# A change to a kernel

A Trainium2 kernel in Tile. Each change is traced through the code before it is run; then its result is given, and at the end why.

## The inputs

From the reference program:

~~~python
D_MODEL = 2048
BATCH = 1
SEQ = 256
DEPTH = 1
DEC_BATCH = 8
DEC_SEQ = 8
PAST_LEN = 2048
PAGE_SIZE = 128
MIX_WIDTH = D_MODEL
LRU_WIDTH = MIX_WIDTH // 2
LRU_BLOCKS = 8
LRU_BLOCK = LRU_WIDTH // LRU_BLOCKS
CONV_WIDTH = 4
LRU_C = 8.0
RWKV_WIDTH = MIX_WIDTH - LRU_WIDTH
RWKV_HEAD = 64
RWKV_HEADS = RWKV_WIDTH // RWKV_HEAD
DECAY_LORA = 64
A_LORA = 64
G_LORA = 160
SHIFT_WIDTH = 3 * RWKV_WIDTH + DECAY_LORA + A_LORA + G_LORA
P_TOTAL = 2 * LRU_WIDTH + SHIFT_WIDTH
RWKV_SPLITS = [RWKV_WIDTH, 2 * RWKV_WIDTH, 3 * RWKV_WIDTH,
               3 * RWKV_WIDTH + DECAY_LORA, 3 * RWKV_WIDTH + DECAY_LORA + A_LORA]
DECAY_SCALE = math.exp(-0.5)
N_MEM = 256
X_HEADS = 4
X_HEAD_DIM = D_MODEL // X_HEADS
D_FF = 4 * D_MODEL
LN_EPS = 1e-5
GN_EPS = 64e-5
ALPHA = (2 * DEPTH) ** 0.25
BETA = (8 * DEPTH) ** -0.25
kernel_name = "hymba_rglru_rwkv7_memxattn_step"
~~~

The reference program's inputs, by name, type and shape:

~~~text
x_prompt: float32 [1, 256, 2048]
x_sample: float32 [8, 8, 2048]
mem_prompt: float32 [1, 256, 2048]
cache_mem_k: float32 [1, 8, 256, 4, 512]
cache_mem_v: float32 [1, 8, 256, 4, 512]
state_lru_h: float32 [1, 8, 1024]
state_lru_conv: float32 [1, 8, 3, 1024]
state_rwkv_S: float32 [1, 8, 16, 64, 64]
state_rwkv_shift: float32 [1, 8, 3360]
w_in: float32 [1, 2048, 5408]
lru_conv_w: float32 [1, 4, 1024]
lru_conv_b: float32 [1, 1024]
lru_wa: float32 [1, 8, 128, 128]
lru_ba: float32 [1, 1024]
lru_wx: float32 [1, 8, 128, 128]
lru_bx: float32 [1, 1024]
lru_L: float32 [1, 1024]
rwkv_mu: float32 [1, 3360]
rwkv_w0: float32 [1, 1024]
rwkv_w_up: float32 [1, 64, 1024]
rwkv_a0: float32 [1, 1024]
rwkv_a_up: float32 [1, 64, 1024]
rwkv_g_up: float32 [1, 160, 1024]
rwkv_k_k: float32 [1, 1024]
rwkv_k_a: float32 [1, 1024]
rwkv_r_k: float32 [1, 16, 64]
rwkv_ln_w: float32 [1, 1024]
rwkv_ln_b: float32 [1, 1024]
w_out: float32 [1, 2048, 2048]
ln1_g: float32 [1, 2048]
ln1_b: float32 [1, 2048]
xa_wq: float32 [1, 2048, 2048]
xa_wk: float32 [1, 2048, 2048]
xa_wv: float32 [1, 2048, 2048]
xa_wo: float32 [1, 2048, 2048]
ln2_g: float32 [1, 2048]
ln2_b: float32 [1, 2048]
mlp_w1: float32 [1, 2048, 8192]
mlp_w2: float32 [1, 8192, 2048]
ln3_g: float32 [1, 2048]
ln3_b: float32 [1, 2048]
~~~

## The kernel

This version passes the check below. Parts that the changes do not touch are left out, as marked.

~~~python
import math
from contextlib import ExitStack
import numpy as np
import concourse.bass as bass
import concourse.tile as tile
from concourse import mybir
F32 = mybir.dt.float32
F32R = mybir.dt.float32r
AF = mybir.ActivationFunctionType
ALU = mybir.AluOpType
AX = mybir.AxisListType
PSUM = bass.MemoryType.PSUM
DRAM = bass.MemoryType.DRAM
D = 2048
NTOK = 320
NP = 256
KT = 16
HD = 64
NPAIR = 8
ALPHA = 2.0 ** 0.25
DECAY = math.exp(-0.5)
LN_EPS = 1e-5
GN_EPS = 64e-5
XSCALE = 512 ** -0.5
LRU_C = 8.0
T_CODE = [24, 25, 26]
WIN_TILES = []
# ... lines 28 to 30 left out
def _groups(n, first):
    g, m = [], 0
    while m < n:
        s = first if m == 0 else 1
        g.append((m, s))
        m += s
    return g
G_IN = _groups(len(WIN_TILES), 4)
G_SQ = _groups(16, 4)
G_V = [(0, 4), (4, 4), (8, 4), (12, 4)]
G_WO = [(0, 4), (4, 2)] + [(m, 1) for m in range(6, 16)]
C_ID, C_BO, C_ONE, C_ML, C_MU = 0, 128, 256, 384, 384 + 320
C_BM = C_MU + 256
C_MB = C_BM + 8
C_N = C_MB + 64
def _const_block():
# ... lines 47 to 53 left out
    same = (t[:, None] // 8 == t[None, :] // 8).astype(np.float32)
# ... lines 55 to 57 left out
    c[:, C_ML:C_ML + 320] = np.tile(ml.reshape(64, 320), (2, 1))
    c[:, C_MU:C_MU + 256] = np.tile(mu.reshape(64, 256), (2, 1))
    c[:, C_BM:C_BM + 8] = (p[:, None] % 64 // 8 == np.arange(8)[None, :])
    off = (t[:, None] // 32 == t[None, :] // 32) & (t[:, None] // 16 > t[None, :] // 16)
    c[:, C_MB:C_MB + 64] = np.tile(off, (2, 1))
    return c
VEC = {}
_n = 0
# ... lines 66 to 71 left out
NVEC = _n
DER = {}
# ... lines 74 to 78 left out
NDER = _n
NTMP = 18
NPB = 3
MARGIN = 0.3
KSTEP = 0.0
class Sched:
    def __init__(self):
        self.clock = 0.0
        self.free = {"V": 0.0, "A": 0.0, "G": 0.0}
        self.tasks = []
        self.cur = None
    def account(self, e, op, a, k):
        out = a[0] if a else k["out"]
        n = 1
        for d in out.shape[1:]:
            n *= d
        if e == "T":
            m = a[1].shape[-1]
            if a[1].dtype == F32R:
                c = max(n / 2400.0, 0.107)
            else:
                c = max(m / 128 * 0.214, 4 * n / 2400.0)
                c *= 0.3 if m <= 32 else 0.75 if m <= 64 else 1.0
            self.clock += c
            if self.cur is not None:
                self.cur.t = max(self.cur.t, self.clock + 0.2)
            return
        if e == "V":
            c = 0.06 + 5.5e-3 * n if op == "reciprocal" else 0.12 + 1.06e-3 * n
        elif e == "A":
            c = 0.22 + 0.75e-3 * n
        else:
            c = 0.15 + 2.1e-3 * n
        t = self.clock if self.cur is None else max(self.clock, self.cur.t)
        end = max(self.free[e], t) + c
        self.free[e] = end
        if self.cur is not None:
            self.cur.t = end + 0.1
    def dma(self, t=2.5):
        if self.cur is not None:
            self.cur.t = max(self.clock, self.cur.t) + t
    def add(self, gen, name=None, after=0.0):
        self.tasks.append(Task(gen, name, self.clock + after))
    def alive(self, name):
        return any(t.name == name for t in self.tasks)
    def step(self, task):
        prev, self.cur = self.cur, task
        task.t = max(task.t, self.clock)
        try:
            x = next(task.gen)
            task.pe = x == PE
            if x and x != PE:
                task.t = max(task.t, self.clock) + x
        except StopIteration:
            self.tasks.remove(task)
        self.cur = prev
    def tick(self, budget=2.0):
        c0 = self.clock
        moved = True
        while moved:
            moved = False
            for task in list(self.tasks):
                if task not in self.tasks:
                    continue
                if task.pe:
                    ok = task.t + MARGIN <= self.clock and self.clock - c0 <= budget
                else:
                    ok = task.t <= self.clock + 0.1
                if ok:
                    self.step(task)
                    moved = True
    def drain(self, upto=None):
        while self.tasks and (upto is None or self.alive(upto)):
            t = min(self.tasks, key=lambda t: t.t)
            if t.pe:
                self.clock = max(self.clock, t.t)
            self.step(t)
class Task:
    def __init__(self, gen, name, t):
        self.gen, self.name, self.t, self.pe = gen, name, t, True
PE = "PE"
class Eng:
    def __init__(self, eng, e, sch):
        self._x = (eng, e, sch)
    def __getattr__(self, op):
        eng, e, sch = self._x
        f = getattr(eng, op)
        def call(*a, **k):
            r = f(*a, **k)
            sch.account(e, op, a, k)
            return r
        return call
class Stream:
    def __init__(self, nc, sch, A, V, G, raw, hp, lp, srcs, ahead_load, ahead_conv):
        self.nc, self.sch, self.A, self.V, self.G = nc, sch, A, V, G
        self.raw, self.hp, self.lp = raw, hp, lp
        self.srcs = srcs
        self.al, self.ac = ahead_load, ahead_conv
        self.n_load = self.n_conv = 0
        self.r, self.c = {}, {}
        self.on_pool = lambda k: False
    def load(self):
        k = self.n_load
        t = self.raw.tile([128, 1024], F32, name="wraw")
        self.nc.sync.dma_start(t, self.srcs[k])
        self.r[k] = t
        self.n_load += 1
    def conv(self):
        k = self.n_conv
        t = self.r.pop(k)
        h = self.hp.tile([128, 1024], F32R, name="wh")
        l = self.lp.tile([128, 1024], F32R, name="wl")
        cur, self.sch.cur = self.sch.cur, None
        self.A.copy(h, t)
        if self.on_pool(k):
            self.G.tensor_tensor(l, t, h.bitcast(F32), op=ALU.subtract)
        else:
            self.V.tensor_sub(l, t, h.bitcast(F32))
        self.sch.cur = cur
        self.c[k] = (h, l)
        self.n_conv += 1
    def get(self, i):
        while self.n_load < min(len(self.srcs), i + 1 + self.al):
            self.load()
        while self.n_conv < min(self.n_load, i + 1 + min(i, self.ac)):
            self.conv()
        return self.c.pop(i)
def body(ctx, tc, I, O):
    nc = tc.nc
    ctx.enter_context(tc.manual_schedule())
    sch = Sched()
    V, A, G, T = (Eng(e, n, sch) for e, n in ((nc.vector, "V"), (nc.scalar, "A"), (nc.gpsimd, "G"), (nc.tensor, "T")))
    mult, add, sub, mx = ALU.mult, ALU.add, ALU.subtract, ALU.max
    cst = ctx.enter_context(tc.tile_pool(name="cst", bufs=1))
    up = ctx.enter_context(tc.tile_pool(name="units", bufs=1))
    rawp = ctx.enter_context(tc.tile_pool(name="wraw", bufs=4))
    hp = ctx.enter_context(tc.tile_pool(name="wh", bufs=3))
    lp = ctx.enter_context(tc.tile_pool(name="wl", bufs=3))
    psp = ctx.enter_context(tc.tile_pool(name="ps", bufs=8, space=PSUM))
    drp = ctx.enter_context(tc.tile_pool(name="dr", bufs=1, space=DRAM))
    def ax():
        return psp.tile([128, 512], F32, name="ps")
    K = cst.tile([128, C_N], F32, name="K")
    W = cst.tile([128, NVEC], F32, name="W")
    E = cst.tile([128, NDER], F32, name="E")
# ... lines 224 to 226 left out
    ML = K[:, C_ML:C_ML + 320].rearrange("p (c s) -> p c s", c=5)
    MU = K[:, C_MU:C_MU + 256].rearrange("p (c a t) -> p c a t", c=2, a=2)
    BM = K[:, C_BM:C_BM + 8]
    MB = K[:, C_MB:C_MB + 64]
    def vec(name, i, w=1):
        return W[:, VEC[name] + i:VEC[name] + i + w]
    def der(name, i=0, w=1):
        return E[:, DER[name] + i:DER[name] + i + w]
    sh_out = cst.tile([128, 27, 9], F32, name="sh_out")
    cv_out = cst.tile([128, 8, 9, 3], F32, name="cv_out")
    h_out = cst.tile([128, 8, 9], F32, name="h_out")
    srcs = []
    base = {}
    def reg(key, name, i0, n):
        base[key] = len(srcs)
        srcs.extend(I[name][i0 + i] for i in range(n))
# ... lines 243 to 253 left out
    st = Stream(nc, sch, A, V, G, rawp, hp, lp, srcs, 3, 2)
    def mm_piece(i, p, g, act, N, ps, after=None):
        h, l = st.get(i)
        kpp = 8 // g
        for j in range(kpp):
# ... lines 259 to 268 left out
            if after is not None:
                after(kt)
    def mm_group(first, g, act, N, after=None):
        ps = [ax() for _ in range(g)]
        for p in range(2 * g):
            mm_piece(first + p, p, g, act, N, ps, after)
        return ps
    def linear(name, groups, act, N, epilogue, last=None):
        pos = base[name]
        for m0, g in groups:
            ps = mm_group(pos, g, act, N, last if (m0, g) == groups[-1] else None)
            pos += 2 * g
            for i in range(g):
                epilogue(m0 + i, ps[i])
    def unit(i, n=NTOK, dt=F32R):
        return up.tile([128, 4, n], dt, tag=f"u{i}", name=f"u{i}")
    class Act:
        def __init__(self, units, n=NTOK, prod=None):
            self.H = [None] * 4
            self.L = [None] * 4
            self.units, self.n, self.prod = units, n, prod
            self.made = 0
            self.ahead = 2
        def need(self, kt):
            if self.prod is not None:
                while self.made <= min(kt, KT - 1):
                    self.prod(self.made)
                    self.made += 1
        def _get(self, kt):
            q = kt // 4
            if self.H[q] is None:
                self.H[q] = self.units[2 * q](self.n)
                self.L[q] = self.units[2 * q + 1](self.n)
            return q, kt % 4
        def h(self, kt):
            q, r = self._get(kt)
            return self.H[q][:, r, :]
        def l(self, kt):
            q, r = self._get(kt)
            return self.L[q][:, r, :]
        def __call__(self, kt):
            return self.h(kt), self.l(kt)
        def put(self, kt, raw, pool=False):
            h, l = self(kt)
            A.copy(h, raw)
            if pool:
                G.tensor_tensor(l, raw, h.bitcast(F32), op=sub)
            else:
                V.tensor_sub(l, raw, h.bitcast(F32))
    U = [lambda n, i=i: unit(i, n) for i in range(12)]
    Yraw = [unit(8 + i, dt=F32) for i in range(4)]
    def yt(m):
        return Yraw[m // 4][:, m % 4, :]
# ... lines 322 to 336 left out
        A.activation(t0, t0, AF.Exp, scale=-1.0)
        yield
        V.tensor_scalar(t1, t0, 2.0, None, op0=add)
# ... lines 340 to 350 left out
        V.scalar_tensor_tensor(t3, t2, 2.0, t3, op0=mult, op1=add)
        V.tensor_scalar(der("sp8", 0, 8), t3, LRU_C, None, op0=mult)
        V.tensor_scalar(der("nsp8", 0, 8), t3, -LRU_C, None, op0=mult)
    mk = drp.tile([16, 128, NP], F32, name="mk")
    mv = drp.tile([128, 2, D], F32, name="mv")
    with ExitStack() as mx_ctx:
        tp = mx_ctx.enter_context(tc.tile_pool(name="tmp", bufs=NTMP))
        pp = mx_ctx.enter_context(tc.tile_pool(name="pair", bufs=NPB))
        p2 = mx_ctx.enter_context(tc.tile_pool(name="pair2", bufs=2))
        p1 = mx_ctx.enter_context(tc.tile_pool(name="one", bufs=1))
        def tmp(n=NTOK):
            return tp.tile([128, 352], F32, name="t")[:, :n]
        xr = {}
        def x_tile(kt):
            xr[kt] = t = tmp()
            nc.sync.dma_start(t, I["x"][kt // 2][:, kt % 2, :])
            if kt % 2 and st.n_load < 4:
                st.load()
            if kt == 7:
                nc.sync.dma_start(W, I["vecs"])
                nc.sync.dma_start(K, I["cst"])
        def x_prod(kt):
            while len(xr) < min(kt + 4, KT):
                x_tile(len(xr))
            X.put(kt, xr[kt], pool=kt % 2 == 1)
            if kt == 12:
                sch.add(derive(), "der", 1.0)
        X = Act(U[0:8], prod=x_prod)
        x_tile(0)
        st.load()
        code = p1.tile([128, NTOK], F32, name="code")
        sg = p1.tile([128, 2, NTOK], F32, name="sg")
        d1 = p1.tile([128, NTOK], F32, name="d1")
        nc.gpsimd.memset(d1, 0.0)
        MS = 64 * 16 + 16
        bm = [drp.tile([45 * MS], F32, name=f"bm{i}") for i in range(2)]
        bx = [drp.tile([45 * MS], F32, name=f"bx{i}") for i in range(2)]
# ... lines 388 to 390 left out
        def blocks(t, h):
            return bass.AP(tensor=t.tensor, offset=t.offset + 4 * h * MS, ap=[[64, 64], [8 * MS, 5], [1, 64]])
        def diag(t):
            return bass.AP(tensor=t.tensor, offset=t.offset, ap=[[MS, 40], [64, 16], [1, 16]])
        def shifted(j, ps, out):
            ue = tmp(329)
            us = ue[:, 257:329].rearrange("p (b t) -> p b t", t=9)
            G.memset(ue[:, 0:1], 0.0)
            G.tensor_copy(us[:, :, 0:1], vec("sh", 8 * j, 8).unsqueeze(2))
            A.copy(ue[:, 1:257], ps[:, :NP])
            A.copy(us[:, :, 1:9], ps[:, NP:NTOK].rearrange("p (b t) -> p b t", t=8))
            dd = tmp(329)
            G.tensor_tensor(dd[:, 0:328], ue[:, 0:328], ue[:, 1:329], op=sub)
            V.scalar_tensor_tensor(out[:, :NP], dd[:, :NP], vec("mu", j), ue[:, 1:257], op0=mult, op1=add)
            V.scalar_tensor_tensor(out[:, NP:NTOK].rearrange("p (b t) -> p b t", t=8),
                                   dd[:, 257:329].rearrange("p (b t) -> p b t", t=9)[:, :, 0:8],
                                   vec("mu", j), us[:, :, 1:9], op0=mult, op1=add)
            G.tensor_copy(sh_out[:, j, 0:1], ue[:, 256:257])
            G.tensor_copy(sh_out[:, j, 1:9], us[:, :, 8:9].rearrange("p b o -> p (b o)"))
        def codes(i, ps):
            z = tmp()
            shifted(24 + i, ps, z)
            if i == 0:
                A.activation(code[0:64], z[0:64], AF.Tanh)
                A.copy(code[64:128], z[64:128])
            else:
                o = sg[:, i - 1, :]
                A.activation(o, z, AF.Tanh, scale=0.5)
                V.tensor_scalar(o, o, 0.5, 0.5, op0=mult, op1=add)
        def starts(ap):
            return [ap[:, 0:NP].rearrange("p (c t) -> p c t", t=64)[:, :, 0],
                    ap[:, NP:NTOK].rearrange("p (b t) -> p b t", t=8)[:, :, 0]]
        def c5(ap):
            return ap.rearrange("p (c t) -> p c t", t=64)
        HS = (slice(0, 64), slice(64, 128))
        LW = {}
        def loras(p):
            LW[p] = p2.tile([128, 128], F32, name="lw")
            nc.sync.dma_start(LW[p], I["lora"][p, :, 0])
        def mm(o, a, b, start=True, stop=True):
            T.matmul(o, a, b, start=start, stop=stop, skip_group_check=True)
        def rwkv(p, zr, zk, zv):
            lw = LW.pop(p)
            k2 = tmp()
            A.activation(k2, zk, AF.Square, scale=vec("kk", p))
            pw, pa = ax(), ax()
            T.matmul(pw[:, :NTOK], lw[0:64, :], code[0:64, :], start=True, stop=True)
            T.matmul(pa[:, :NTOK], lw[64:128, :], code[64:128, :], start=True, stop=True)
            yield
            th, w, wi = tmp(), tmp(), tmp()
            A.activation(th, pw[:, :NTOK], AF.Tanh, scale=0.5, bias=der("w0h", p))
            A.activation(w, th, AF.Exp, scale=-0.5 * DECAY, bias=der("mdec"))
            A.activation(wi, th, AF.Exp, scale=0.5 * DECAY, bias=der("pdec"))
            ta, km = th, tmp()
            A.activation(ta, pa[:, :NTOK], AF.Tanh, scale=0.5, bias=der("a0h", p))
            A.activation(km, ta, AF.Identity, scale=der("ka2", p), bias=der("ka1", p))
            for a, b in zip(starts(d1), starts(w)):
                G.tensor_copy(a, b)
# ... lines 449 to 455 left out
            rk = tmp()
            V.scalar_tensor_tensor(rk, zr, vec("rk", p), km, op0=mult, op1=mult)
            kk = k2
            V.tensor_scalar(kk, pn[:, :NTOK], 1e-24, None, op0=mx)
# ... lines 460 to 464 left out
            bv = pp.tile([128, NTOK], F32, name="bv")
# ... lines 466 to 468 left out
            V.reciprocal(kk, kk)
            V.scalar_tensor_tensor(kk, zk, vec("kk", p), kk, op0=mult, op1=mult)
            yield
            G.tensor_tensor(wi, wi, kk, op=mult)
            G.tensor_tensor(kk, kk, ta, op=mult)
            AR = pp.tile([128, 5, 2, 64], F32, name="AR")
            BK = p1.tile([128, 5, 2, 64], F32, name="BK")
            sch.cur.t -= 1.6
            V.reciprocal(Pi, P)
            V.tensor_mul(BK[:, :, 1, :], c5(km), c5(Pi))
# ... lines 479 to 485 left out
            M1 = pp.tile([128, 5, 64], F32, name="M1")
# ... lines 487 to 490 left out
            PT = pp.tile([128, 12], F32, name="PT")
# ... lines 492 to 499 left out
            BT = pp.tile([128, 4, 2, 64], F32, name="BT")
# ... lines 501 to 507 left out
            VT = pp.tile([128, 4, 64], F32, name="VT")
# ... lines 509 to 515 left out
            N1 = pp.tile([128, 4, 64], F32, name="N1")
# ... lines 517 to 524 left out
            MN = pp.tile([128, 4, 2, 64], F32, name="MN")
# ... lines 526 to 529 left out
            G4 = pp.tile([128, 2, 2, 64], F32, name="G4")
            B4 = pp.tile([128, 2, 64], F32, name="B4")
            UV = pp.tile([128, 2, 64], F32, name="UV")
# ... lines 533 to 545 left out
            lg = p2.tile([128, 2, 128], F32, name="lg")
            nc.sync.dma_start(lg, I["lora"][p, :, 1:3])
            S0 = p2.tile([128, 8, 64], F32, name="S0")
# ... lines 549 to 551 left out
            XT = inv["XT"]
# ... lines 553 to 556 left out
            S = None
            for c in range(4):
# ... lines 559 to 563 left out
                R = p2.tile([128, 64], F32, name="R")
                V.tensor_copy(R, pr[:, 0:64])
                if c:
                    ts_ = p2.tile([128, 64], F32, name="ts")
# ... lines 568 to 571 left out
                Uc = p2.tile([128, 64], F32, name="U")
# ... lines 573 to 577 left out
                Sn = p2.tile([128, 64], F32, name="S")
# ... lines 579 to 588 left out
                S = Sn
# ... lines 590 to 620 left out
        def invert(p, M1, res):
# ... lines 622 to 626 left out
            Mp = p1.tile([40, 16, 16], F32, name="Mp")
            Xp = p1.tile([40, 16, 16], F32, name="Xp")
            tt = p1.tile([40, 64], F32, name="tt")
# ... lines 630 to 632 left out
            Mb = p1.tile([128, 5, 64], F32, name="Mb")
# ... lines 634 to 648 left out
            Xn = p1.tile([128, 5, 64], F32, name="Xn")
# ... lines 650 to 652 left out
            XT = p2.tile([128, 5, 64], F32, name="XT")
# ... lines 654 to 656 left out
            Q = [slice(32 * g, 32 * g + 32) for g in range(4)]
# ... lines 658 to 662 left out
            Z = p1.tile([128, 5, 32], F32, name="Z")
# ... lines 664 to 681 left out
            Z = p1.tile([128, 5, 32], F32, name="Z")
# ... lines 683 to 694 left out
        def sample(p, S0, AR, XT, G4, B4, UV, PT, res):
            lo = HS[1]
            RO = p1.tile([128, 2, 2, 64], F32, name="RO")
# ... lines 698 to 711 left out
            R = p1.tile([128, 64], F32, name="R4")
# ... lines 713 to 719 left out
            um = [p1.tile([128, 8, 64], F32, name=f"um{i}") for i in range(2)]
# ... lines 721 to 742 left out
        def lru_load(i):
            if i < 8:
                lru["w", i] = p2.tile([128, 2, 128], F32, name="lruw")
                nc.sync.dma_start(lru["w", i], I["lru_w"][i])
        def lru_task(i, ue):
# ... lines 748 to 766 left out
            r, ti = tmp(), tmp()
            A.activation(r, pa[:, :NTOK], AF.Exp, scale=-1.0, bias=der("nba", i))
            A.activation(ti, px[:, :NTOK], AF.Tanh, scale=0.5, bias=der("bxh", i))
            lru_load(i + 1)
            yield
# ... lines 772 to 775 left out
            a, ta = tmp(), tmp()
            A.activation(a, r, AF.Exp, scale=der("nsp8", i))
            A.activation(ta, r, AF.Tanh, scale=der("sp8", i))
            A.activation(r, a, AF.Square)
            yield
            V.scalar_tensor_tensor(r, r, 1.0, ta, op0=add, op1=mult)
            yield
            A.activation(r, r, AF.Sqrt, scale=0.25)
            yield
            G.tensor_tensor(r, r, ti, op=mult)
            a0 = a[:, NP:NTOK].rearrange("p (b t) -> p b t", t=8)[:, :, 0]
            r0 = r[:, NP:NTOK].rearrange("p (b t) -> p b t", t=8)[:, :, 0]
            t8 = p1.tile([128, 8], F32, name="t8")
            G.tensor_tensor(t8, a0, vec("h0", 8 * i, 8), op=mult)
            G.tensor_tensor(r0, r0, t8, op=add)
            G.memset(a0, 0.0)
# ... lines 792 to 795 left out
            nc.gpsimd.tensor_copy(h_out[:, i, 1:9], h[:, NP:NTOK].rearrange("p (b t) -> p b t", t=8)[:, :, 7])
            while ("u", i) not in lru:
                yield 1.0
            u = lru.pop(("u", i))
            q = r
            yield
# ... lines 802 to 805 left out
            yield
            A.activation(q, q, AF.Tanh, scale=math.sqrt(2.0 / math.pi))
            yield
            V.scalar_tensor_tensor(q, q, 1.0, u, op0=add, op1=mult)
            V.scalar_tensor_tensor(yt(i), q, 0.5, h, op0=mult, op1=mult)
        z = {}
        def on_win(m, ps):
            kind, i = WIN_TILES[m]
            if m == 3:
                sch.drain("der")
            if kind == "c":
                codes(i, ps)
            elif kind in "rkv":
                t = tmp()
                shifted({"r": 0, "k": 8, "v": 16}[kind] + i, ps, t)
                z[kind, i] = t
                if kind == "v":
                    sch.drain(("rwkv", i - NPB))
                    sch.add(rwkv(i, z.pop(("r", i)), z.pop(("k", i)), z.pop(("v", i))), ("rwkv", i), 2.0)
                elif kind == "r":
                    loras(i)
            elif kind == "x":
                ue = tmp(347)
                us = ue[:, 259:347].rearrange("p (b t) -> p b t", t=11)
                G.memset(ue[:, 0:3], 0.0)
                G.tensor_copy(us[:, :, 0:3], vec("cv", 24 * i, 24).rearrange("p (b t) -> p b t", t=3))
                A.copy(ue[:, 3:259], ps[:, :NP])
                A.copy(us[:, :, 3:11], ps[:, NP:NTOK].rearrange("p (b t) -> p b t", t=8))
                sch.drain(("lru", i - 1))
                sch.add(lru_task(i, ue), ("lru", i), 1.0)
            else:
                u = tmp()
                A.copy(u, ps[:, :NTOK])
                lru["u", i] = u
        lru_load(0)
        st.on_pool = lambda k: k % 3 == 2
        def mem_prod(kt):
            t = tmp(NP)
            nc.sync.dma_start(t, I["mem"][kt // 4][:, kt % 4, :])
            Mm.put(kt, t, pool=kt % 2 == 1)
        Mm = Act(U[0:8], NP, prod=mem_prod)
        linear("w_in", G_IN, X, NTOK, on_win, lambda kt: Mm.need(kt) if kt % 4 == 3 and kt < 15 else None)
        st.on_pool = lambda k: False
        def on_k(m, ps):
            t = tmp(NP)
            A.copy(t, ps[:, :NP])
            nc.gpsimd.dma_start(mk[m], t)
            nc.gpsimd.dma_start(O["mem_k"][m], t)
        linear("wk", G_SQ, Mm, NP, on_k)
        sch.drain()
        nc.gpsimd.dma_start(O["shift"], sh_out)
        nc.gpsimd.dma_start(O["conv"], cv_out)
        nc.gpsimd.dma_start(O["lru_h"], h_out)
    def v_group(g, first, pool):
        ps = [ax() for _ in range(2)]
        for p in range(8):
            h, l = st.get(first + p)
            for j in range(2):
                kt = 2 * p + j
                wh, wl = h[:, j * 512:j * 512 + 512], l[:, j * 512:j * 512 + 512]
                for m in range(2):
                    sch.tick()
                    s = slice(m * 128, m * 128 + 128)
                    T.matmul(ps[m], Mm.h(kt)[:, s], wh, start=(kt == 0), stop=False)
                    T.matmul(ps[m], Mm.h(kt)[:, s], wl, start=False, stop=False)
                    T.matmul(ps[m], Mm.l(kt)[:, s], wh, start=False, stop=(kt == KT - 1))
        for m in range(2):
            t = pool.tile([128, 512], F32, name="av", bufs=1)
            A.copy(t, ps[m])
            nc.gpsimd.dma_start(mv[:, m, g * 512:g * 512 + 512], t)
            nc.gpsimd.dma_start(O["mem_v"][:, m, g * 512:g * 512 + 512], t)
    class Norm:
        def __init__(self, pool, gname, bname, dt):
            self.d = dt
            self.s1 = pool.tile([128, NTOK], F32, name="s1", bufs=1)
            self.s2 = pool.tile([128, NTOK], F32, name="s2", bufs=1)
            self.cb = pool.tile([128, NTOK], F32, name="cb", bufs=1)
            self.pool, self.gn, self.bn = pool, gname, bname
        def at(self, m):
            return self.d[m // 4][:, m % 4, :]
        def seen(self, m):
            d = self.at(m)
            if m == 0:
                p = ax()
                T.matmul(p[:, :NTOK], ones, d, start=True, stop=True)
                A.activation(self.cb, p[:, :NTOK], AF.Copy, scale=1.0 / 128)
            if m == KT - 1:
                self.p1, self.p2 = ax()[:, :NTOK], ax()[:, :NTOK]
                T.matmul(self.p1, ones, self.s1, start=True, stop=False)
                T.matmul(self.p2, ones, self.s2, start=True, stop=False)
            V.tensor_sub(d, d, self.cb)
            if m == 0:
                G.tensor_copy(self.s1, d)
                A.activation(self.s2, d, AF.Square)
            else:
                q = self.pool.tile([128, NTOK], F32, name="sq", bufs=2)
                A.activation(q, d, AF.Square)
                if m < KT - 1:
                    G.tensor_tensor(self.s1, self.s1, d, op=add)
                    V.tensor_add(self.s2, self.s2, q)
                else:
                    T.matmul(self.p1, ones, d, start=False, stop=True)
                    T.matmul(self.p2, ones, q, start=False, stop=True)
                    A.activation(der("t0"), der("eps"), AF.Sqrt)
        def finish(self):
            rs = self.s2
            A.activation(self.cb, self.p1, AF.Square, scale=1.0 / D)
            V.scalar_tensor_tensor(rs, self.p2, 1.0 / D, self.cb, op0=mult, op1=sub)
            A.activation(self.s1, self.p1, AF.Copy, scale=1.0 / D)
            A.activation(rs, rs, AF.Sqrt, bias=der("eps"))
            V.reciprocal(rs, rs)
        def out(self, m, pool=False):
            d = self.at(m)
            e = G if pool else V
            e.tensor_tensor(d, d, self.s1, op=sub)
            e.tensor_tensor(d, d, self.s2, op=mult)
            A.activation(d, d, AF.Identity, scale=vec(self.gn, m), bias=vec(self.bn, m))
            return d
    def dtiles():
        return [unit(8 + i, dt=F32) for i in range(4)]
    rp = ctx.enter_context(tc.tile_pool(name="runits", bufs=1, reuse_waits="tile"))
    RU = [lambda n, i=i: rp.tile([128, 4, n], F32R, tag=f"r{i}", name=f"r{i}") for i in range(8)]
    with ExitStack() as c:
        wp = c.enter_context(tc.tile_pool(name="n1", bufs=2, reuse_waits="tile"))
        sp = c.enter_context(tc.tile_pool(name="soft", bufs=1, reuse_waits="tile"))
        cp = c.enter_context(tc.tile_pool(name="cache", bufs=4, reuse_waits="tile"))
        Y = Act(RU, prod=lambda kt: Y.put(kt, yt(kt), pool=kt % 2 == 1))
        def ahead(act):
            for kt in range(KT):
                act.need(kt)
                sch.cur.t = min(sch.free["A"], sch.free["V"])
                yield
        sch.add(ahead(Y))
        for g in range(3):
            v_group(g, base["wv"] + 8 * g, sp)
        n1 = Norm(wp, "g1", "b1", dtiles())
        xres = {}
        def on_out(m, ps):
            for k in range(m, min(m + 2, KT)):
                if k not in xres:
                    xres[k] = wp.tile([128, NTOK], F32, name="rs")
                    nc.gpsimd.dma_start(xres[k], I["x"][k // 2][:, k % 2, :])
            V.scalar_tensor_tensor(n1.at(m), xres[m], ALPHA, ps[:, :NTOK], op0=mult, op1=add)
            n1.seen(m)
        linear("w_out", G_SQ, Y, NTOK, on_out)
        n1.finish()
        X1 = Act(RU, prod=lambda m: X1.put(m, n1.out(m), pool=True))
        sch.add(ahead(X1), None, 6.0)
        v_group(3, base["wv3"], sp)
        At = Act(U[0:8])
        At.ahead = 0
        def softmax(ps, pr):
            mxt = sp.tile([128, 8], F32, name="mx")
            sv = ps.rearrange("p (g m) -> p g m", g=2)
            V.tensor_reduce(mxt[:, 0:2], sv, axis=AX.X, op=ALU.max)
            V.tensor_scalar(mxt[:, 2:4], mxt[:, 0:2], -XSCALE, None, op0=mult)
            sch.cur.t += 0.6
            yield
            for g in range(2):
                A.activation(pr[:, g, :], sv[:, g, :], AF.Exp, scale=XSCALE, bias=mxt[:, 2 + g:3 + g],
                             accum_out=mxt[:, 4 + g:5 + g])
            yield
# ... lines 968 to 970 left out
        def attend_prompt(h, q):
# ... lines 972 to 979 left out
            yield
            while sch.alive(("attp", h - 1)):
                yield 0.5
            vt_ = ring["v"][9 * h]
            pr = sp.tile([128, 2, 256], F32, name="pr")
            yield from softmax(ps, pr)
            yield PE
            pt = ax()
# ... lines 988 to 992 left out
            prT = sp.tile([128, 2, 256], F32, name="prT")
            A.copy(prT, pt.rearrange("p (m t) -> p m t", m=2))
            yield PE
            for d2 in range(2):
# ... lines 997 to 1002 left out
                for dd in range(2):
                    kk_ = 4 * h + 2 * d2 + dd
                    o = pa[:, dd * 256:dd * 256 + 256]
                    A.copy(At.h(kk_)[:, :NP], o)
                    V.tensor_sub(At.l(kk_)[:, :NP], o, At.h(kk_)[:, :NP].bitcast(F32))
                sch.cur.t = sch.clock
# ... lines 1009 to 1011 left out
        def attend_sample(h, q):
# ... lines 1013 to 1024 left out
            pr = sp.tile([128, 2, 256], F32, name="prs")
# ... lines 1026 to 1033 left out
            prT = sp.tile([128, 2, 256], F32, name="prTs")
            A.copy(prT, pt.rearrange("p (m t) -> p m t", m=2))
            yield PE
            for g2 in range(2):
# ... lines 1038 to 1046 left out
                av = sp.tile([128, 512], F32, name="av", bufs=1)
                A.copy(av, pa)
                yield PE
                pt = ax()
# ... lines 1051 to 1055 left out
                for g in range(4):
                    hh = At.H[h][:, :, c0 + 8 * g:c0 + 8 * g + 8]
                    A.copy(hh, v[:, :, 40 * g:40 * g + 8])
                    V.tensor_sub(At.L[h][:, :, c0 + 8 * g:c0 + 8 * g + 8], v[:, :, 40 * g:40 * g + 8],
                                 hh.bitcast(F32))
# ... lines 1061 to 1064 left out
        def load_k():
            if len(ring["k"]) < len(order):
                h, b = order[len(ring["k"])]
                t = cp.tile([128, 4, 256], F32, name="kc")
                nc.gpsimd.dma_start(t, mk[4 * h:4 * h + 4].rearrange("k p m -> p k m") if b < 0 else I["cache_k"][h, b])
                ring["k"].append(t)
        def load_v():
            if len(ring["v"]) < len(order):
                h, b = order[len(ring["v"])]
                t = cp.tile([128, 2, 512], F32, name="vc")
                nc.gpsimd.dma_start(t, mv[:, :, h * 512:h * 512 + 512] if b < 0 else I["cache_v"][h, b])
                ring["v"].append(t)
        for _ in range(4):
            load_k()
            load_v()
        def on_q(m, ps):
            h = m // 4
            q = sp.tile([128, NTOK], F32, name="q", bufs=6)
            qs.setdefault(h, []).append(q)
            A.copy(q, ps[:, :NTOK])
            if m % 4 == 3:
                At.h(4 * h)
                q = qs.pop(h)
                sch.add(attend_prompt(h, q), ("attp", h), 3.0)
                sch.add(attend_sample(h, q), ("atts", h), 4.0)
        linear("wq", G_SQ, X1, NTOK, on_q)
        def at_need(kt):
            if kt == 12:
                sch.drain()
        At.prod = at_need
        def residual(nm, pool, Xa, m, ps):
            t = pool.tile([128, NTOK], F32, name="rs")
            V.scalar_tensor_tensor(t, Xa.h(m).bitcast(F32), ALPHA, ps, op0=mult, op1=add)
            V.scalar_tensor_tensor(nm.at(m), Xa.l(m).bitcast(F32), ALPHA, t, op0=mult, op1=add)
            nm.seen(m)
        n2 = Norm(wp, "g2", "b2", dtiles())
        def on_wo(m, ps):
            residual(n2, wp, X1, m, ps[:, :NTOK])
        ps = [ax() for _ in range(6)]
        for i0, n in ((0, 6), (8, 3), (6, 2), (11, 1)):
# ... lines 1105 to 1109 left out
        base["wo"] = base["wo", 12]
        linear("wo", G_WO[2:], At, NTOK, on_wo)
        n2.finish()
        X2 = Act(RU, prod=lambda m: X2.put(m, n2.out(m), pool=True))
        X2.need(3)
    with ExitStack() as c:
        hb = c.enter_context(tc.tile_pool(name="hid", bufs=1, reuse_waits="tile"))
        wp = c.enter_context(tc.tile_pool(name="n3", bufs=2, reuse_waits="tile"))
        HU = [lambda n, i=i: hb.tile([128, 4, n], F32R, name=f"h{i}") for i in range(8)]
        n3 = None
        for ch in range(4):
            H = Act(U[0:8] if ch % 2 == 0 else HU)
            def on_1(m, ps):
                r = wp.tile([128, NTOK], F32, name="r1")
                A.activation(r, ps[:, :NTOK], AF.Relu)
                G.tensor_tensor(r, r, r, op=mult)
                H.put(m, r)
            def on_2(m, ps):
                a = n3.at(m)
                p = ps[:, :NTOK]
                if ch == 0:
                    t = wp.tile([128, NTOK], F32, name="rs")
                    V.scalar_tensor_tensor(t, X2.h(m).bitcast(F32), ALPHA, p, op0=mult, op1=add)
                    V.scalar_tensor_tensor(a, X2.l(m).bitcast(F32), ALPHA, t, op0=mult, op1=add)
                else:
                    V.tensor_add(a, a, p)
                if ch == 3:
                    n3.seen(m)
            linear(("w1", ch), G_SQ, X2, NTOK, on_1)
            if n3 is None:
                n3 = Norm(wp, "g3", "b3", dtiles())
            linear(("w2", ch), G_SQ, H, NTOK, on_2)
        n3.finish()
        for m in range(KT):
            nc.sync.dma_start(O["y"][m], n3.out(m, pool=m % 8 in (1, 4, 6)))
def _pieces(w, groups):
    out = []
    for m0, g in groups:
        s = w[:, m0 * 128:(m0 + g) * 128].reshape(2 * g, 8 // g, 128, g * 128)
        out.append(s.transpose(0, 2, 1, 3).reshape(2 * g, 128, 1024))
    return np.concatenate(out, 0)
def _cols(v):
    return np.ascontiguousarray(v.reshape(-1, 128).T)
def _layout(a):
    f = np.float32
# ... lines 1155 to 1160 left out
    base = 2048
    codes = np.zeros((D, 384), f)
    codes[:, :288] = w[:, base + 3072:]
    tiles = {"x": 0, "g": 1024, "r": base, "k": base + 1024, "v": base + 2048}
    cols = [codes[:, i * 128:i * 128 + 128] if k == "c" else w[:, tiles[k] + i * 128:tiles[k] + i * 128 + 128]
            for k, i in WIN_TILES]
    r["w_in"] = _pieces(np.concatenate(cols, 1), G_IN)
# ... lines 1168 to 1192 left out
    v = np.zeros((128, NVEC), f)
    def put(name, x):
        v[:, VEC[name]:VEC[name] + x.shape[1]] = x
    put("mu", _cols(mu))
# ... lines 1197 to 1210 left out
_OUTS = {"y": (16, 128, NTOK), "mem_k": (16, 128, NP), "mem_v": (128, 2, D), "lru_h": (128, 8, 9),
# ... lines 1212 to 1225 left out
def kernel(**inputs):
    import concourse.bacc as _bacc
    from concourse.bass_utils import run_bass_kernel_spmd as _run
    arrays = _layout({k: np.asarray(v) for k, v in inputs.items()})
    nc = _bacc.Bacc("TRN2", target_bir_lowering=False, num_devices=1)
    I = {k: nc.dram_tensor("in_" + k, x.shape, mybir.dt.from_np(x.dtype), kind="ExternalInput").ap()
         for k, x in arrays.items()}
    O = {k: nc.dram_tensor("out_" + k, s, F32, kind="ExternalOutput").ap() for k, s in _OUTS.items()}
    with tile.TileContext(nc) as tc, ExitStack() as ctx:
        body(ctx, tc, I, O)
    r = _run(nc, [{"in_" + k: x for k, x in arrays.items()}], core_ids=[0])
    return _unlayout({k: r.results[0]["out_" + k] for k in _OUTS})
~~~

## The check

Each version is built for the chip and then run in the instruction-level simulator with its race detector on. The run must end, and the outputs must be finite and agree with the reference within bounds. A version can fail by a data race, a semaphore race, a deadlock, NaN or inf, wrong values, a read of memory that it has not written, or a refusal by the build. The simulator fills memory that was never written with NaN and refuses most reads of bytes that still belong to an earlier tile. Tile gives a tile its slot at its first write; tiles of one tag take their slots in the order in which the code first writes them, while other ready work may be reordered; a deadlock over slots is found when the kernel is built. The race detector takes semaphore waits and drains, with what follows from them, as order. Queue order serves between TensorE's matmuls and transposes, except in the row-tile case below; on another engine it does not order a compute instruction's write after an earlier compute instruction's read, whatever the distance. It also counts as data races, when nothing orders them, two engines on one PSUM bank and 32-partition quadrant, reads included; two matmuls from different row tiles of one tiling mode into one bank and quadrant; and two Pool instructions in which different Q7 cores both read or both write the same 16 partitions, the cores being counted from each operand's start partition. A wait on an engine's compute instruction covers its earlier compute instructions. Most reads of SBUF or PSUM bytes last written under another tensor's name are refused, padding included.

## Change 1, to the kernel above

~~~diff
--- before.py
+++ after.py
@@ -80,6 +80,7 @@
 NTMP = 18
 NPB = 3
 MARGIN = 0.3
+QUEUE = 0.7
 KSTEP = 0.0
 class Sched:
     def __init__(self):
@@ -87,6 +88,7 @@
         self.free = {"V": 0.0, "A": 0.0, "G": 0.0}
         self.tasks = []
         self.cur = None
+        self.poll = lambda: None
     def account(self, e, op, a, k):
         out = a[0] if a else k["out"]
         n = 1
@@ -117,8 +119,12 @@
     def dma(self, t=2.5):
         if self.cur is not None:
             self.cur.t = max(self.clock, self.cur.t) + t
-    def add(self, gen, name=None, after=0.0):
-        self.tasks.append(Task(gen, name, self.clock + after))
+    def add(self, gen, name=None, after=0.0, eng=None):
+        self.tasks.append(Task(gen, name, self.clock + after, eng is None, eng))
+    def run(self, gen, name=None):
+        task = Task(gen, name, self.clock)
+        self.tasks.append(task)
+        self.step(task)
     def alive(self, name):
         return any(t.name == name for t in self.tasks)
     def step(self, task):
@@ -127,13 +133,15 @@
         try:
             x = next(task.gen)
             task.pe = x == PE
-            if x and x != PE:
+            task.eng = x if x in self.free else None
+            if isinstance(x, float):
                 task.t = max(task.t, self.clock) + x
         except StopIteration:
             self.tasks.remove(task)
         self.cur = prev
     def tick(self, budget=2.0):
         c0 = self.clock
+        self.poll()
         moved = True
         while moved:
             moved = False
@@ -144,6 +152,8 @@
                     ok = task.t + MARGIN <= self.clock and self.clock - c0 <= budget
                 else:
                     ok = task.t <= self.clock + 0.1
+                    if task.eng:
+                        ok = ok and self.free[task.eng] <= self.clock + QUEUE
                 if ok:
                     self.step(task)
                     moved = True
@@ -154,8 +164,8 @@
                 self.clock = max(self.clock, t.t)
             self.step(t)
 class Task:
-    def __init__(self, gen, name, t):
-        self.gen, self.name, self.t, self.pe = gen, name, t, True
+    def __init__(self, gen, name, t, pe=True, eng=None):
+        self.gen, self.name, self.t, self.pe, self.eng = gen, name, t, pe, eng
 PE = "PE"
 class Eng:
     def __init__(self, eng, e, sch):
@@ -177,6 +187,20 @@
         self.n_load = self.n_conv = 0
         self.r, self.c = {}, {}
         self.on_pool = lambda k: False
+        self.pend = []
+        sch.poll = self.poll
+    def poll(self, upto=None):
+        while self.pend:
+            k, t, h, l, when = self.pend[0]
+            if when > self.sch.clock and (upto is None or k > upto):
+                return
+            self.pend.pop(0)
+            cur, self.sch.cur = self.sch.cur, None
+            if self.on_pool(k):
+                self.G.tensor_tensor(l, t, h.bitcast(F32), op=ALU.subtract)
+            else:
+                self.V.tensor_sub(l, t, h.bitcast(F32))
+            self.sch.cur = cur
     def load(self):
         k = self.n_load
         t = self.raw.tile([128, 1024], F32, name="wraw")
@@ -190,11 +214,8 @@
         l = self.lp.tile([128, 1024], F32R, name="wl")
         cur, self.sch.cur = self.sch.cur, None
         self.A.copy(h, t)
-        if self.on_pool(k):
-            self.G.tensor_tensor(l, t, h.bitcast(F32), op=ALU.subtract)
-        else:
-            self.V.tensor_sub(l, t, h.bitcast(F32))
         self.sch.cur = cur
+        self.pend.append((k, t, h, l, self.sch.free["A"]))
         self.c[k] = (h, l)
         self.n_conv += 1
     def get(self, i):
@@ -202,6 +223,7 @@
             self.load()
         while self.n_conv < min(self.n_load, i + 1 + min(i, self.ac)):
             self.conv()
+        self.poll(i)
         return self.c.pop(i)
 def body(ctx, tc, I, O):
     nc = tc.nc
@@ -401,21 +423,25 @@
             A.copy(us[:, :, 1:9], ps[:, NP:NTOK].rearrange("p (b t) -> p b t", t=8))
             dd = tmp(329)
             G.tensor_tensor(dd[:, 0:328], ue[:, 0:328], ue[:, 1:329], op=sub)
+            G.tensor_copy(sh_out[:, j, 0:1], ue[:, 256:257])
+            G.tensor_copy(sh_out[:, j, 1:9], us[:, :, 8:9].rearrange("p b o -> p (b o)"))
+            sch.cur.t -= 0.5
+            yield
             V.scalar_tensor_tensor(out[:, :NP], dd[:, :NP], vec("mu", j), ue[:, 1:257], op0=mult, op1=add)
             V.scalar_tensor_tensor(out[:, NP:NTOK].rearrange("p (b t) -> p b t", t=8),
                                    dd[:, 257:329].rearrange("p (b t) -> p b t", t=9)[:, :, 0:8],
                                    vec("mu", j), us[:, :, 1:9], op0=mult, op1=add)
-            G.tensor_copy(sh_out[:, j, 0:1], ue[:, 256:257])
-            G.tensor_copy(sh_out[:, j, 1:9], us[:, :, 8:9].rearrange("p b o -> p (b o)"))
         def codes(i, ps):
             z = tmp()
-            shifted(24 + i, ps, z)
+            yield from shifted(24 + i, ps, z)
+            yield
             if i == 0:
                 A.activation(code[0:64], z[0:64], AF.Tanh)
                 A.copy(code[64:128], z[64:128])
             else:
                 o = sg[:, i - 1, :]
                 A.activation(o, z, AF.Tanh, scale=0.5)
+                yield
                 V.tensor_scalar(o, o, 0.5, 0.5, op0=mult, op1=add)
         def starts(ap):
             return [ap[:, 0:NP].rearrange("p (c t) -> p c t", t=64)[:, :, 0],
@@ -430,6 +456,8 @@
         def mm(o, a, b, start=True, stop=True):
             T.matmul(o, a, b, start=start, stop=stop, skip_group_check=True)
         def rwkv(p, zr, zk, zv):
+            while sch.alive(("shift", p)) or sch.alive("codes"):
+                yield 0.5
             lw = LW.pop(p)
             k2 = tmp()
             A.activation(k2, zk, AF.Square, scale=vec("kk", p))
@@ -814,10 +842,10 @@
             if m == 3:
                 sch.drain("der")
             if kind == "c":
-                codes(i, ps)
+                sch.run(codes(i, ps), "codes")
             elif kind in "rkv":
                 t = tmp()
-                shifted({"r": 0, "k": 8, "v": 16}[kind] + i, ps, t)
+                sch.run(shifted({"r": 0, "k": 8, "v": 16}[kind] + i, ps, t), ("shift", i))
                 z[kind, i] = t
                 if kind == "v":
                     sch.drain(("rwkv", i - NPB))
@@ -890,10 +918,13 @@
                 T.matmul(p[:, :NTOK], ones, d, start=True, stop=True)
                 A.activation(self.cb, p[:, :NTOK], AF.Copy, scale=1.0 / 128)
             if m == KT - 1:
+                sch.drain(self.gn)
                 self.p1, self.p2 = ax()[:, :NTOK], ax()[:, :NTOK]
                 T.matmul(self.p1, ones, self.s1, start=True, stop=False)
                 T.matmul(self.p2, ones, self.s2, start=True, stop=False)
             V.tensor_sub(d, d, self.cb)
+            if m < KT - 1:
+                yield "A"
             if m == 0:
                 G.tensor_copy(self.s1, d)
                 A.activation(self.s2, d, AF.Square)
@@ -901,12 +932,15 @@
                 q = self.pool.tile([128, NTOK], F32, name="sq", bufs=2)
                 A.activation(q, d, AF.Square)
                 if m < KT - 1:
+                    yield "V"
                     G.tensor_tensor(self.s1, self.s1, d, op=add)
                     V.tensor_add(self.s2, self.s2, q)
                 else:
                     T.matmul(self.p1, ones, d, start=False, stop=True)
                     T.matmul(self.p2, ones, q, start=False, stop=True)
                     A.activation(der("t0"), der("eps"), AF.Sqrt)
+        def add(self, m):
+            sch.run(self.seen(m), self.gn if m < KT - 1 else None)
         def finish(self):
             rs = self.s2
             A.activation(self.cb, self.p1, AF.Square, scale=1.0 / D)
@@ -921,6 +955,19 @@
             e.tensor_tensor(d, d, self.s2, op=mult)
             A.activation(d, d, AF.Identity, scale=vec(self.gn, m), bias=vec(self.bn, m))
             return d
+    def normed(nm, Xa, name):
+        Xa.prod = lambda m: sch.drain((name, m))
+        def make(m):
+            d = nm.at(m)
+            V.tensor_sub(d, d, nm.s1)
+            V.tensor_mul(d, d, nm.s2)
+            yield "A"
+            A.activation(d, d, AF.Identity, scale=vec(nm.gn, m), bias=vec(nm.bn, m))
+            A.copy(Xa.h(m), d)
+            yield "G"
+            G.tensor_tensor(Xa.l(m), d, Xa.h(m).bitcast(F32), op=sub)
+        for m in range(KT):
+            sch.add(make(m), (name, m), sch.free["V"] - sch.clock, "V")
     def dtiles():
         return [unit(8 + i, dt=F32) for i in range(4)]
     rp = ctx.enter_context(tc.tile_pool(name="runits", bufs=1, reuse_waits="tile"))
@@ -946,11 +993,11 @@
                     xres[k] = wp.tile([128, NTOK], F32, name="rs")
                     nc.gpsimd.dma_start(xres[k], I["x"][k // 2][:, k % 2, :])
             V.scalar_tensor_tensor(n1.at(m), xres[m], ALPHA, ps[:, :NTOK], op0=mult, op1=add)
-            n1.seen(m)
+            n1.add(m)
         linear("w_out", G_SQ, Y, NTOK, on_out)
         n1.finish()
-        X1 = Act(RU, prod=lambda m: X1.put(m, n1.out(m), pool=True))
-        sch.add(ahead(X1), None, 6.0)
+        X1 = Act(RU)
+        normed(n1, X1, "x1")
         v_group(3, base["wv3"], sp)
         At = Act(U[0:8])
         At.ahead = 0
@@ -1096,7 +1143,7 @@
             t = pool.tile([128, NTOK], F32, name="rs")
             V.scalar_tensor_tensor(t, Xa.h(m).bitcast(F32), ALPHA, ps, op0=mult, op1=add)
             V.scalar_tensor_tensor(nm.at(m), Xa.l(m).bitcast(F32), ALPHA, t, op0=mult, op1=add)
-            nm.seen(m)
+            nm.add(m)
         n2 = Norm(wp, "g2", "b2", dtiles())
         def on_wo(m, ps):
             residual(n2, wp, X1, m, ps[:, :NTOK])
@@ -1110,8 +1157,8 @@
         base["wo"] = base["wo", 12]
         linear("wo", G_WO[2:], At, NTOK, on_wo)
         n2.finish()
-        X2 = Act(RU, prod=lambda m: X2.put(m, n2.out(m), pool=True))
-        X2.need(3)
+        X2 = Act(RU)
+        normed(n2, X2, "x2")
     with ExitStack() as c:
         hb = c.enter_context(tc.tile_pool(name="hid", bufs=1, reuse_waits="tile"))
         wp = c.enter_context(tc.tile_pool(name="n3", bufs=2, reuse_waits="tile"))
@@ -1119,11 +1166,19 @@
         n3 = None
         for ch in range(4):
             H = Act(U[0:8] if ch % 2 == 0 else HU)
+            def hidden(m, ps):
+                r = wp.tile([128, NTOK], F32, name="r1", bufs=4)
+                A.activation(r, ps[:, :NTOK], AF.Relu)
+                yield "G"
+                G.tensor_tensor(r, r, r, op=mult)
+                yield "A"
+                A.copy(H.h(m), r)
+                yield "V"
+                V.tensor_sub(H.l(m), r, H.h(m).bitcast(F32))
             def on_1(m, ps):
-                r = wp.tile([128, NTOK], F32, name="r1")
-                A.activation(r, ps[:, :NTOK], AF.Relu)
-                G.tensor_tensor(r, r, r, op=mult)
-                H.put(m, r)
+                sch.run(hidden(m, ps), ("h", m))
+            H.prod = lambda kt: sch.drain(("h", kt))
+            H.ahead = 0
             def on_2(m, ps):
                 a = n3.at(m)
                 p = ps[:, :NTOK]
@@ -1134,7 +1189,7 @@
                 else:
                     V.tensor_add(a, a, p)
                 if ch == 3:
-                    n3.seen(m)
+                    n3.add(m)
             linear(("w1", ch), G_SQ, X2, NTOK, on_1)
             if n3 is None:
                 n3 = Norm(wp, "g3", "b3", dtiles())
~~~

### Trace

**Step 1. The diff, in order.**
- `QUEUE`, `Sched.poll`, `add(..., eng)`, `run`, `step`, `tick`, `Task.eng`: emission order is now gated by the modelled backlog of an engine; no buffer is touched.
- `Stream.poll/pend`: the subtraction that fills `wl` (3 slots) is emitted after the copy that fills `wh` (3), and reads `wraw` (4) later.
- `shifted`, `codes`: become tasks; touch tag `t` (18 slots), `sh_out`, `code`, `sg`.
- `rwkv`: waits on the task names `("shift", p)` and `"codes"`.
- `Norm.seen`: becomes a generator started by `Norm.add`; touches `s1`, `s2`, `cb`, tag `sq` (`bufs=2`), PSUM `p1`, `p2`.
- `normed`: replaces `put` plus `out` for X1 and X2; touches RU tiles and `u8`..`u11`.
- `hidden`: replaces the body of `on_1`; tag `r1` goes from 2 to 4 slots; `H.prod` drains.

**Step 2. Stream.** Can `wl` be read unwritten, or a `wraw` slot be reused too early? `get(i)` loads to i+3, converts to i+2, then runs `self.poll(i)`, which emits every pending subtraction with `k <= upto`. So l(i) is written before `c.pop(i)`. Load i+3 takes the raw slot of i-1, whose last reader was emitted in `get(i-1)`. l(i+2) takes the slot of l(i-1), whose matmuls are all emitted. `self.poll(i)` closes it.

**Step 3. Shift tasks.** Could `rwkv` read zr, zk or zv before the deferred writes? The first lines are `while sch.alive(("shift", p)) or sch.alive("codes"): yield 0.5`. All three tiles of pair p carry the name `("shift", p)`, so the reads follow. `sh_out` goes out after `sch.drain()`. The total of live `t` tiles cannot be formed, since `rwkv` and `lru_task` are partly left out.

**Step 4. normed.** X2's tasks read `nm.s1` and `nm.s2` after the pool `n1` is closed. Can a new tile of `n3` or `hid` be written over them first? The first such write is `r1` in `on_1(0)`, at the end of the first group, which covers kt 0..15; `Xa.prod = lambda m: sch.drain((name, m))` has then emitted every read. The RU tiles of X1 are last read in `residual` for m=15, before `normed(n2, ...)` is called. This holds, given that `mm_piece` (partly left out) calls `need`.

**Step 5. hidden.** Five `r1` tiles with 4 slots? The first group starts four tasks; m=4 comes 48 matmuls later, 48 x 0.133 = 6.4 us. Four Pool multiplications of 0.82 us end by about 4 us, and the copy and subtraction take 0.46 each. The first `r1` is finished by then. `H` is rebound only after w2 has drained every `("h", kt)`.

**Step 6. `sq` in w_out.** Its two slots must serve tasks that pause between `A.activation(q, d, AF.Square)` and `V.tensor_add(self.s2, self.s2, q)`, with `yield "V"` between. How many q may be open? Nothing in the code counts them: the gate is only `self.free["V"] <= clock + 0.7`. After the first group, with times from its end and V idle, V is booked to 4.5 by four pairs of scalar_tensor_tensor and sub. A weight subtraction polled near 2.2 books V to 5.7. q1 is emitted near 2.7, q2 near 3.6, q3 near 4.5; q1's add needs clock 5.0 or more. So the write of q3 can precede q1's reader in program order. It waits on an add that is later on Vector. The Scalar copy for the weight subtraction ahead of that add was issued before q3, so here the engines can still go round, if the builder allows it.

**Step 7. `sq` in wo.** Here `ps = [ax() for _ in range(6)]` holds six outputs and `linear("wo", G_WO[2:], ...)` starts at m=6. Lines 1105 to 1109 are left out, but all six accumulations must end before their epilogues, as the last pieces are (6,2) and (11,1). The loop's six `on_wo` calls are taken as adjacent.

Each call puts two scalar_tensor_tensor and one sub on Vector, 3 x 0.46 = 1.38 us. Sub ends: m0 1.75, m1 3.1, m2 4.5, m3 5.9, m4 7.3, m5 8.6. Weight subtractions polled near 2.2 and 4.7 book V to 9.8 and then 11.0.

Tasks pass the "A" gate as their own t arrives: q1 near 3.1, q2 near 4.5, q3 near 5.9. The add of q1 needs V's booking within 0.7 of the clock, no earlier than 10.3. So q3 is written third with q1 and q2 both unread.

Next: at 6.9 m=6 ends, `on_wo(6)` books V to 12.4, and the next `get` emits `self.A.copy(h, t)`, behind q3 on ScalarE. Its `when` is about 7.9, so `poll` near 8.1 emits `self.V.tensor_sub(l, t, h.bitcast(F32))`, still ahead of q1's add.

**Step 8. The cycle.** ScalarE: q3's Square waits for q1's slot, so for Vector's add of q1; the copy to h stands behind it. Vector: the subtraction waits for that copy; the add of q1 stands behind the subtraction. Skill guidance has ScalarE and VectorE as strict FIFO queues, so neither passes its head. Could reordering save it? The body enters `tc.manual_schedule()`, which suggests that the written order is kept per engine. The old `seen` emitted the Square and the add in one call, so at most one q was open.

**Step 9. Remaining places.** In `seen(15)`, `sch.drain(self.gn)` runs within a task listed in `self.tasks`. With an older task alive at a larger t, `min` would choose the running generator and Python would raise an error. By m=15 each single group's 6.4 us exceeds Vector's roughly 4.2 us of work, so the backlog should be gone. Is s1's copy by seen(0) ahead of the adds? Task 0 stands first in the list with the smallest t, and finishes in its "A" step. The final PSUM matmuls use separate banks.

**Step 10. Weighing.** Values and races look ordered by Tile's own dependencies. The weak place is `sq` with two slots under tasks gated by separate engine backlogs, worst with six epilogues in wo. The forecast is a deadlock over slots, found at the build. The doubt lies in the left-out lines 1105 to 1109 and the tick placement in `mm_piece`.

Verdict before the run: it deadlocks (chance of passing: 27 in 100).

### Result

The version deadlocked.

~~~text
DeadlockException: Deadlock detected!
Tile sq_12130 (needed by I-12131, InstActivation from kernel.py::177) is waiting for a slot of tag 'sq' (without tag= or offset=, a tile's tag is its name) of pool 'n1' (bufs=2); all of that tag's slots are held by sq_12099, sq_12115.
Tile wraw_12244 (needed by I-12245, InstDMACopy from kernel.py::207) is waiting for a slot of tag 'wraw' (without tag= or offset=, a tile's tag is its name) of pool 'wraw' (bufs=4); all of that tag's slots are held by wraw_12104, wraw_12143, wraw_12177, wraw_12214.
If the tiles on a line above must be live at the same time, raise bufs= for their tag or give some of them another tag.
  line 1289, in kernel: with tile.TileContext(nc) as tc, ExitStack() as ctx:
~~~

## Trying a fix

Steps 6 to 8 found it: sq_12130 is the third Square's tile; sq_12099 and sq_12115 hold both slots, their tensor_add still unwritten. wraw_12244 starves behind it. A repair must write each old reader before its slot's next writer; r1 deserves the same bound.

~~~diff
--- before.py
+++ after.py
@@ -910,4 +910,5 @@
             self.cb = pool.tile([128, NTOK], F32, name="cb", bufs=1)
             self.pool, self.gn, self.bn = pool, gname, bname
+            self.done = 0
         def at(self, m):
             return self.d[m // 4][:, m % 4, :]
@@ -919,5 +920,4 @@
                 A.activation(self.cb, p[:, :NTOK], AF.Copy, scale=1.0 / 128)
             if m == KT - 1:
-                sch.drain(self.gn)
                 self.p1, self.p2 = ax()[:, :NTOK], ax()[:, :NTOK]
                 T.matmul(self.p1, ones, self.s1, start=True, stop=False)
@@ -925,4 +925,6 @@
             V.tensor_sub(d, d, self.cb)
             if m < KT - 1:
+                while self.done < m - 1:
+                    yield 0.5
                 yield "A"
             if m == 0:
@@ -933,4 +935,6 @@
                 A.activation(q, d, AF.Square)
                 if m < KT - 1:
+                    while self.done < m:
+                        yield 0.5
                     yield "V"
                     G.tensor_tensor(self.s1, self.s1, d, op=add)
@@ -940,5 +944,8 @@
                     T.matmul(self.p2, ones, q, start=False, stop=True)
                     A.activation(der("t0"), der("eps"), AF.Sqrt)
+            self.done = m + 1
         def add(self, m):
+            if m == KT - 1:
+                sch.drain(self.gn)
             sch.run(self.seen(m), self.gn if m < KT - 1 else None)
         def finish(self):
@@ -1177,4 +1184,6 @@
                 V.tensor_sub(H.l(m), r, H.h(m).bitcast(F32))
             def on_1(m, ps):
+                if m >= 4:
+                    sch.drain(("h", m - 4))
                 sch.run(hidden(m, ps), ("h", m))
             H.prod = lambda kt: sch.drain(("h", kt))
~~~

With done, Square m is written only after the adds of all tasks up to m-2, and the adds go in order, so two sq slots suffice; four r1 slots are bounded likewise. No space is added. The waits keep tasks alive longer, so the drain before task 15 moves out of its running generator. The remaining risk is a later fault that the build never reached, in normed or hidden. Chance of passing: 77 in 100.

The patched version passed the check.

The run confirms that no slot deadlock and no other checked fault remains in the patched version, which was not run on a chip. It cures the `sq` fault and keeps every `yield` of the change. Given up is a third Square ahead of the first add. No run tested alone the `r1` drain or the moved `sch.drain(self.gn)`. That the two adds were "still unwritten" is likely, not printed, and so is the reading of sq_12130 as the third Square: the message gives no count of Squares. Tag `t`, under the shift tasks, still has no count.

## Why change 1 failed

The rule is that a tile's last reader must come, in written order, before the write that needs its slot, whenever a queue can hold that reader behind the waiting write. It comes from `bufs=2` together with the written order per engine, which step 8 reads from `tc.manual_schedule()`. The gate `self.free[task.eng] <= self.clock + QUEUE` measures backlog and counts no tiles. Before the change one call of `seen` wrote the Square and its add.

On a chip. The build stops while the instructions are being ordered, so no program exists and nothing reaches a chip.

The trace in hindsight. Steps 6 to 8 decided it, and the arithmetic of steps 5 to 8 holds on recount: 0.46 for a 320-wide Vector operation, 1.38 for three, 6.4 us for 48 matmuls. The message confirms the tag and adds a full `wraw` ring, which the trace did not forecast; it names no reader and leaves open which linear stopped. The timeline of step 7 is therefore unconfirmed; it and step 4 also rested on left-out lines. Step 8's reading of `manual_schedule` fits the result. As for step 9's worry about draining inside a running task, the patched version drains before task 15 starts.

To carry over. When a helper becomes a generator that can pause between writing a pooled tile and emitting its last reader, count how many such tiles can be open against `bufs`, and check what stands ahead of that reader on its engine's queue.
